# A change to a kernel

A Trainium2 kernel in raw Bass. Each change is traced through the code before it is run; then its result is given, and at the end why.

## The inputs

From the reference program:

~~~python
D_MODEL = 1024
BATCH = 1
SEQ = 256
DEPTH = 2
N_EVEN = (DEPTH + 1) // 2
N_ODD = DEPTH // 2
HEAD_DIM = 64
CONV_W = 3
A_W = D_MODEL // 2
B_W = D_MODEL - A_W
POOL_WINDOWS = (2, 4, 8, 16)
N_POOL = len(POOL_WINDOWS)
POOL_G = B_W // N_POOL
EV_IN_W = 3 * A_W + B_W
MIX_W = A_W + B_W
H_FOX = D_MODEL // (2 * HEAD_DIM)
H_MOBA = D_MODEL // (2 * HEAD_DIM)
H_ATT = H_FOX + H_MOBA
ATT_W = H_ATT * HEAD_DIM
OD_IN_W = 3 * ATT_W + H_FOX
ATTN_SCALE = HEAD_DIM ** -0.5
FOX_Q_BLOCK = 128
MOBA_BLOCK = 256
MOBA_TOPK = 3
MOBA_Q_CHUNK = 32
T5_BUCKETS = 32
T5_MAX_DIST = 128
FORGET_BIAS_INIT = 2.0
D_FF = 2816
RMS_EPS = 1e-6
GRID_W = 64
CTX_LEN = 256
N_MIXERS = 2
N_A = (DEPTH + 1) // 2
N_B = DEPTH // 2
MLA_HEADS = 8
QK_NOPE = 128
QK_ROPE = 64
V_DIM = 128
QK_DIM = QK_NOPE + QK_ROPE
Q_LORA = 384
KV_LORA = 256
ROPE_THETA = 10000.0
Q_BLOCK = 128
GM_CHUNK = 128
GM_GROUPS = 8
GM_HALF = 2 * D_MODEL
GM_GROUP_DIM = GM_HALF // GM_GROUPS
FFN_HIDDEN = 4 * D_MODEL
N_MOD = 6
def setup_inputs(seed=0):
    out = dict(first_inputs(seed))
    for name, value in second_inputs(seed + 1).items():
        if name != "x":
            out[name + "_2"] = value
    return out
def setup_inputs(seed=0):
    import zlib
    import numpy as np
    out = dict(_drawn_inputs(seed))
    spreads = {}
    factors = {'ffn_conv_b': 7.127,
     'ctx_2': 3.587,
     'norm_mix_g_2': 3.264,
     'mla_q_a_norm_2': 8.0,
     'mla_kv_a_norm_2': 8.0,
     'mla_q_norm_2': 8.0,
     'mla_k_norm_2': 8.0,
     'gm_ln_g_2': 5.544,
     'gm_ln_b_2': 24.295,
     'gm_bs_2': 5.722,
     'norm_ffn_g_2': 4.521}
    for name, (base, spread) in spreads.items():
        noise = np.random.default_rng([zlib.crc32(name.encode()), seed]).standard_normal(out[name].shape)
        drawn = base * np.exp(spread * noise) if base else spread * noise
        out[name] = jnp.asarray(drawn.astype(out[name].dtype))
    for name, factor in factors.items():
        out[name] = (out[name] * factor).astype(out[name].dtype)
    return out
~~~

## The kernel

This version passes the check below. Parts that the changes do not touch are left out, as marked.

~~~python
from contextlib import ExitStack
import concourse.bass as bass
from concourse import mybir
F32 = mybir.dt.float32
F32R = mybir.dt.float32r
ALU = mybir.AluOpType
ACT = mybir.ActivationFunctionType
AX = mybir.AxisListType
P = 128
S = 256
TT = S // P
D = 1024
# ... lines 13 to 21 left out
HEADS = 16
# ... lines 23 to 57 left out
def build(nc, I, out):
    ctx = ExitStack()
    with ctx:
# ... lines 61 to 75 left out
        st = sb("st", [P, 88])
# ... lines 77 to 110 left out
        def f_src(w, c0=0, stride=256, n=256):
            v = kview(w)
            return lambda j: v[:, :, bass.ds(val(j * stride + c0), n)]
# ... lines 114 to 123 left out
        for c0 in EV_COLS:
            add(f_src(ev_w, c0), KB, 256)
# ... lines 126 to 228 left out
        AT = group("at", "qk", "v_sb", "v_act", "z_ps", "z", "nabs", "ez", "ln", "neg", "f_ps", "f", "lbc", "s_ps", "s_sb",
                   "max", "exp", "rec", "p", "t_ps", "pt", "o_ps", "ohi", "a_ready")
        LA = group("la", "kv_sb", "q_sb", "lsq", "lrstd", "lscaled", "lt_ps", "lxf", "lhi", "l_ready", "kpe", "a_ps", "a_sq",
                   "a_ms", "a_rstd", "kn", "qpe", "kq_ps", "kq", "s_ps", "max", "exp", "rec", "p", "t_ps", "pt_a", "pt_d",
# ... lines 233 to 236 left out
        NORM = {n: k for k, n in enumerate(
            ["ev", "ffn0", "od", "ffn1", "ctx", "lat", "relu0", "gm", "relu1"])}
        H_READY = {"ffn0": 0, "od": 2, "ffn1": 4, "final": 6, "lat": 8, "relu0": 10, "gm": 12, "relu1": 14, "out": 16}
        RSTD = {n: k for k, n in enumerate(
            ["ev", "ffn0", "od", "ffn1", "ctx", "final", "lat", "relu0", "gm", "relu1"])}
        RCOL = dict({n: 2 * k for n, k in NORM.items()}, final=18)
        RESIDUAL = {n: k for k, n in enumerate(["ffn0", "od", "ffn1", "final", "relu0", "gm", "relu1", "out"])}
        MOD_COUNT = {"ctx": 1, "lat": 1, "relu0": 2, "gm": 3, "relu1": 4}
        @block.sync
        def _(sp):
# ... lines 247 to 255 left out
            def load_gated(layer, base):
# ... lines 257 to 260 left out
                with sp.Fori(0, LOOP1 - LOOP0) as i:
# ... lines 262 to 264 left out
                    for m, (src, k, n) in enumerate(views):
# ... lines 266 to 271 left out
            def load_paired(f, w, base, steps, loop0, loop1):
# ... lines 273 to 275 left out
                with sp.Fori(0, (loop1 - loop0) // 2) as i:
# ... lines 277 to 281 left out
                    for m, (src, k, n) in enumerate(views):
# ... lines 283 to 327 left out
        def _(act):
# ... lines 329 to 338 left out
            def squares(name, src):
                for t in range(TT):
# ... lines 341 to 348 left out
                    nc.scalar.activation(junk, src[:, t, :], ACT.Square, accum_out=st[:, c:c + 1]).then_inc(sq_done, 1)
# ... lines 350 to 388 left out
                split(T_EV + m + 4)
            for m in range(2):
                t = T_EV + 2 + 3 * m
                act.wait_ge(w_used, t + 1)
                nc.scalar.activation(ev_c, ps[(2 + 3 * m) % 4][:, :], ACT.Copy).then_inc(EV["gate"], 1)
                split(t + 4)
                act.wait_ge(EV["prod"], m + 1)
                for b in range(2):
                    nc.scalar.activation(ev_a[:, b, :], ev_cv[:, b, 2:258], ACT.Copy,
                                         scale=col("ev_conv_w", 8 + 2 * m + b)).then_inc(EV["tap2"], 1)
                split(t + 5)
                if m == 0:
                    act.wait_ge(EV["pool_ready"], 1)
                    nc.scalar.activation(a_hi[:, 1024:2048], wk(1024, 1024), ACT.Copy).then_inc(EV["phi"], 1)
                split(t + 6)
                act.wait_ge(EV["y"], m + 1)
                nc.scalar.activation(a_hi[:, 512 * m:512 * m + 512], ev_y, ACT.Copy).then_inc(EV["yhi"], 1)
            act.wait_ge(w_used, T_POOL + 1)
            for m in range(2):
                for g in range(2):
                    nc.scalar.activation(wk(1024 + (2 * m + g) * S, S), ps[m][:, g * S:g * S + S],
                                         ACT.Copy, scale=col("ev_pool_scale", 2 * m + g)).then_inc(EV["ybf"], 1)
            act.wait_ge(EV["ybf"], 4)
            nc.scalar.activation(a_hi[:, 1024:2048], wk(1024, 1024), ACT.Copy).then_inc(EV["ybhi"], 1)
            split(T_POOL + 4)
            for j in range(3):
                split(T_EVO + j + 4)
            f_a0 = wk(6144, 512).rearrange("p (b t) -> p b t", b=2)
            f_s, f_p = wk(6656, 512), wk(2048, 512)
            def gated(n, base):
                g = FFN[n]
                def step(j, par):
                    u = j * 4 + (base - 2) if j.c else Aff(base)
                    act.wait_ge(w_used, val(u + 1))
                    for b in range(2):
                        nc.scalar.activation(f_a0[:, b, :], ps[0][:, b * S:b * S + S], ACT.Identity,
                                             scale=vcol("ffn_conv_w", j * 2 + (n * 3 * FFB + 2 * FFB + b)),
                                             bias=vcol("ffn_conv_b", j * 2 + (n * FFB + b))).then_inc(g["a0"], 1)
                    split(u + 4)
                    act.wait_ge(g["conv"], val(j * 2 + 2))
                    nc.scalar.activation(f_s, wk(6144, 512), ACT.Silu).then_inc(g["silu"], 1)
                    split(u + 5)
                    act.wait_ge(g["prod"], val(j + 1))
                    nc.scalar.activation(a_hi[:, par * 512:par * 512 + 512], f_p, ACT.Copy).then_inc(g["ahi"], 1)
                    if j.c:
                        split(u + 6)
                        split(u + 7)
                for j in range(LOOP0):
                    step(Aff(j), j % 2)
                if n == 1:
                    squares("ctx", hs)
                with act.Fori(0, TRIPS) as i:
                    for m in range(2):
                        step(Aff(LOOP0 + m, i, 2), m)
                for j in range(LOOP1, G_STEPS):
                    step(Aff(j), j % 2)
                if n == 1:
                    gains("ctx", lambda b: mod[:, 8 + b:9 + b], lambda b: mod[:, b:b + 1])
                split(base + 4 * G_STEPS + 2)
            norm("ffn0", h, lambda b: col("ffn_norm_g", b), late=T_FFN0 + 3)
            gated(0, T_FFN0)
            norm("od", h, lambda b: col("mix_norm_g", 8 + b), late=T_QK + 3)
            for j in range(8):
                act.wait_ge(w_used, T_QK + j + 1)
                nc.scalar.activation(wk(512 * j, 512), ps[j % 4][:, :], ACT.Copy, scale=HD ** -0.5 if j < 4 else 1.0)\
                    .then_inc(AT["qk"], 1)
                split(T_QK + j + 4)
                if j == 0:
                    act.wait_ge(AT["nabs"], 1)
                    nc.scalar.activation(zf[:, 1, :], zf[:, 1, :], ACT.Exp).then_inc(AT["ez"], 1)
                    act.wait_ge(AT["ez"], 1)
                    nc.scalar.activation(zf[:, 1, :], zf[:, 1, :], ACT.Ln, bias=1.0).then_inc(AT["ln"], 1)
            at_s = wk(6144, 768).rearrange("p (b k) -> p b k", b=2)
            at_pt = wk(6912, 384)
            SEG = [(0, P), (P, 3 * P)]
            def at_exp(i):
                act.wait_ge(AT["max"], 2 * i + 2)
                src = at_s[:, i % 2, :] if i < FOX else ps[i % 2]
                for t, (c0, c1) in enumerate(SEG):
                    nc.scalar.activation(at_s[:, i % 2, c0:c1], src[:, c0:c1], ACT.Exp,
# ... lines 469 to 474 stand in the diff
            for c in range(2):
                nc.scalar.activation(wk(4096 + 512 * c, 512), ps[4 + c][:, :], ACT.Copy).then_inc(AT["v_act"], 1)
# ... lines 477 to 483 stand in the diff
                act.wait_ge(AT["o_ps"], i + 1)
                r = HD * (i % 2)
                nc.scalar.activation(a_hi3[r:r + HD, i // 2, :], ps[4 + i % 2][r:r + HD, 0:S], ACT.Copy).then_inc(AT["ohi"], 1)
            for j in range(3):
                split(T_ODO + j + 4)
            norm("ffn1", h, lambda b: col("ffn_norm_g", 8 + b), late=T_FFN1 + 3)
            gated(1, T_FFN1)
            squares("final", h)
            kva = wk(6144, KT * (KVL + ROPE)).rearrange("p (t d) -> p t d", t=KT)
            cq = wk(2048, TT * QL).rearrange("p (t d) -> p t d", t=TT)
            act.wait_ge(LA["a_ps"], 1)
            for t in range(TT):
                nc.scalar.activation(kva[:, t, :], ps[t][:, 0:KVL + ROPE], ACT.Copy).then_inc(LA["kv_sb"], 1)
            norm("lat", h, lambda b: mod[:, 24 + b:25 + b], lambda b: mod[:, 16 + b:17 + b], late=T_LA + 3)
            act.wait_ge(w_used, T_LA + 2)
            for t in range(TT):
                nc.scalar.activation(kva[:, TT + t, :], ps[6 + t][:, 0:KVL + ROPE], ACT.Copy).then_inc(LA["kv_sb"], 1)
            split(T_LA + 4)
            split(T_LA + 5)
            act.wait_ge(w_used, T_LA + 4)
            for t in range(TT):
                nc.scalar.activation(cq[:, t, :], ps[4 + t][:, 0:QL], ACT.Copy).then_inc(LA["q_sb"], 1)
            split(T_LA + 6)
            split(T_LA + 7)
            act.wait_ge(LA["kv_sb"], 4)
            act.wait_ge(LA["q_sb"], 2)
            for t in range(KT):
                nc.scalar.activation(wk(KVL * t, KVL), kva[:, t, 0:KVL], ACT.Square, accum_out=st[:, 48 + t:49 + t]).then_inc(LA["lsq"], 1)
            for t in range(TT):
                nc.scalar.activation(wk(KT * KVL + QL * t, QL), cq[:, t, :], ACT.Square, accum_out=st[:, 52 + t:53 + t]).then_inc(LA["lsq"], 1)
            for t in range(KT):
                nc.scalar.activation(wk(KT * KVL + TT * QL + ROPE * t, ROPE), kva[:, t, KVL:], ACT.Square, accum_out=st[:, 64 + t:65 + t])\
                    .then_inc(LA["lsq"], 1)
            lf_kv, lf_q = wk(4096, 1024), wk(5120, 768)
            act.wait_ge(LA["lt_ps"], 1)
            for b in range(2):
                nc.scalar.activation(lf_kv[:, 512 * b:512 * b + 512], ps[6 + b][:, :], ACT.Copy, scale=col("mla_kv_a_norm_2", b))\
                    .then_inc(LA["lxf"], 1)
            for b in range(3):
                nc.scalar.activation(lf_q[:, S * b:S * b + S], ps[5 - b // 2][:, S * (b % 2):S * (b % 2) + S], ACT.Copy,
                                     scale=col("mla_q_a_norm_2", b)).then_inc(LA["lxf"], 1)
            la_kta = [wk(512 * p, 512) for p in range(2)]
            la_ktb = [wk(1024 + 512 * p, 512) for p in range(2)]
            la_qt = [wk(2048 + 512 * p, 512) for p in range(2)]
            la_v = [v.rearrange("p (t d) -> p t d", t=KT) for v in (wk(3072, 512), wk(3584, 512), acc[:, 2, 512:1024])]
            la_p = wk(4096, 1024).rearrange("p (t k) -> p t k", t=TT)
            la_pt = wk(5120, 1024)
            la_junk = acc[:, 1, :]
            def la_values(i):
                act.wait_ge(w_used, T_HEAD + i + 1)
                for m in range(2):
                    kv2 = ps[m][:, :].rearrange("p (t d) -> p t d", t=2)
                    nc.scalar.activation(la_v[i % 3][:, 2 * m:2 * m + 2, :], kv2[:, :, NOPE:], ACT.Copy)
                for t in range(KT):
                    nc.scalar.activation(la_junk[:, NOPE * t:NOPE * t + NOPE], ps[t // 2][:, 256 * (t % 2):256 * (t % 2) + NOPE], ACT.Square,
                                         accum_out=st[:, 72 + t:73 + t]).then_inc(LA["a_sq"], 1)
                for t in range(TT):
                    nc.scalar.activation(la_junk[:, KT * NOPE + QKD * t:KT * NOPE + QKD * t + QKD], ps[2][:, QKD * t:QKD * t + QKD], ACT.Square,
                                         accum_out=st[:, 76 + t:77 + t]).then_inc(LA["a_sq"], 1)
                split(T_HEAD + i + 4)
            def la_transposed(i):
                act.wait_ge(LA["kq_ps"], i + 1)
                p = i % 2
                nc.scalar.activation(la_kta[p], ps[3][:, :], ACT.Copy, scale=col("mla_k_norm_2"))
                nc.scalar.activation(la_ktb[p][0:ROPE, :], ps[0][0:ROPE, :], ACT.Copy)
                nc.scalar.activation(la_qt[p][:, 0:S], ps[1][:, 0:S], ACT.Copy, scale=col("mla_q_norm_2"))
                nc.scalar.activation(la_qt[p][0:ROPE, S:2 * S], ps[1][0:ROPE, S:2 * S], ACT.Copy).then_inc(LA["kq"], 1)
            la_values(0)
            la_transposed(0)
            for i in range(MH + 1):
                if i:
                    act.wait_ge(LA["t_ps"], i)
                    nc.scalar.activation(la_pt[:, 0:512], ps[6][:, :], ACT.Copy).then_inc(LA["pt_a"], 1)
                if i + 1 < MH:
                    la_values(i + 1)
                if i < MH:
                    act.wait_ge(LA["max"], i + 1)
                    for t in range(TT):
                        nc.scalar.activation(la_p[:, t, :], ps[4 + t][:, :], ACT.Exp, scale=QKD ** -0.5,
                                             bias=st[:, 82 + t:83 + t], accum_out=st[:, 84 + t:85 + t]).then_inc(LA["exp"], 1)
# ... lines 564 to 593 left out
            for c in range(4):
                act.wait_ge(w_used, T_GMV + 2 * c + 2)
                for t in range(TT):
                    nc.scalar.activation(gm_v[:, t, 512 * c:512 * c + 512], ps[GM_BANK[c] + t][:, :], ACT.Gelu,
                                         accum_out=st[:, 48 + 4 * t + c:49 + 4 * t + c]).then_inc(GM["v"], 1)
# ... lines 599 to 601 left out
            for t in range(TT):
                act.wait_ge(GM["mu"], 1)
                for c in range(4):
                    junk = ps[4 + c][:, :] if t else acc[:, 3 + c // 2, 512 * (c % 2):512 * (c % 2) + 512]
                    nc.scalar.activation(junk, gm_v[:, t, 512 * c:512 * c + 512], ACT.Square,
                                         bias=st[:, 58 + t:59 + t], accum_out=st[:, 64 + 4 * t + c:65 + 4 * t + c])\
# ... lines 608 to 647 left out
        at_s = wk(6144, 768).rearrange("p (b k) -> p b k", b=2)
# ... lines 649 to 669 left out
        SEG = [(0, P), (P, 3 * P)]
        @block.vector
        def _(dve):
# ... lines 673 to 685 left out
            def scale(name, src):
                for t in range(TT):
                    dve.wait_ge(rstd_ready, 2 * RSTD[name] + t + 1)
                    c = RCOL[name] + t
                    nc.vector.tensor_scalar(hs[:, t, :], src[:, t, :], rstd[:, c:c + 1], None, ALU.mult).then_inc(hs_ready, 1)
# ... lines 691 to 703 left out
            def residual(name, last, gate=None):
                for t in range(TT):
# ... lines 706 to 709 left out
                    for c in range(2):
                        hv = h[:, t, 512 * c:512 * c + 512]
                        part = ps[4 + 2 * t + c][:, :]
                        if gate is not None:
                            tmp = wk(6144 + 512 * c, 512)
                            chain(nc.vector.tensor_tensor(tmp, part, gate[:, 512 * c:512 * c + 512], ALU.mult))
# ... lines 716 to 718 left out
            def ada(s, slot, kb, also=None):
# ... lines 720 to 722 left out
                if also is not None:
                    nc.vector.scalar_tensor_tensor(acc[:, also, :], tile, cs[:, bass.ds(val(kb + 8), 1)], acc[:, also, :],
                                                   ALU.mult, ALU.add)
                nc.vector.scalar_tensor_tensor(acc[:, slot, :], tile, cs[:, bass.ds(val(kb), 1)], acc[:, slot, :],
                                               ALU.mult, ALU.add).then_inc(side_used, 1)
# ... lines 728 to 732 left out
            def gain_cols(dst, sums, layer, comp, g):
                chain(shift_cols(dst, sums, layer, comp))
                return nc.vector.scalar_tensor_tensor(mod[:, dst:dst + 8], mod[:, dst:dst + 8], 1.0, g, ALU.add, ALU.mult)
# ... lines 736 to 761 left out
            for g in range(4):
                nc.vector.tensor_tensor(ev_p[:, g, 0:16], sums[g][:, 16:32], pool_tab[:, g, :], ALU.mult)
                last = nc.vector.scalar_tensor_tensor(ev_p[:, g, 16:S], sums[g][:, 32:272], 1.0 / (2 << g),
                                                      ev_u[:, g, 32:272], ALU.mult, ALU.subtract)
            chain(last)
            nc.vector.tensor_tensor(ev_p[:, :, 0:16], ev_p[:, :, 0:16], ev_u[:, :, 16:32], ALU.subtract).then_inc(EV["pool_ready"], 1)
            for m in range(2):
                t = T_EV + 2 + 3 * m
                dve.wait_ge(EV["gate"], m + 1)
                dve.wait_ge(w_used, t + 2)
                nc.vector.tensor_tensor(ev_cv[:, :, 2:258], ps[(3 + 3 * m) % 4][:, :].rearrange("p (b t) -> p b t", b=2),
                                        ev_c, ALU.mult).then_inc(EV["prod"], 1)
                split(t + 4)
                dve.wait_ge(EV["tap2"], 2 * m + 2)
                for tap, done in ((1, EV["tap1"]), (0, EV["conv"])):
                    for b in range(2):
                        av = ev_a[:, b * S:b * S + S]
                        nc.vector.scalar_tensor_tensor(av, ev_cv[:, b, tap:tap + S], col("ev_conv_w", 4 * tap + 2 * m + b),
                                                       av, ALU.mult, ALU.add).then_inc(done, 1)
                    dve.wait_ge(done, 2 * m + 2)
                split(t + 5)
                if m == 0:
                    dve.wait_ge(EV["phi"], 1)
                    nc.vector.tensor_tensor(a_lo[:, 1024:2048], wk(1024, 1024), a_hi[:, 1024:2048].bitcast(F32), ALU.subtract)\
                        .then_inc(EV["pool_a"], 1)
                dve.wait_ge(w_used, t + 3)
                nc.vector.tensor_tensor(ev_y, ps[(4 + 3 * m) % 4][:, :], ev_a, ALU.mult).then_inc(EV["y"], 1)
                split(t + 6)
                dve.wait_ge(EV["yhi"], m + 1)
                c = slice(512 * m, 512 * m + 512)
                nc.vector.tensor_tensor(a_lo[:, c], ev_y, a_hi[:, c].bitcast(F32), ALU.subtract).then_inc(EV["a_ready"], 1)
            dve.wait_ge(EV["ybhi"], 1)
            nc.vector.tensor_tensor(a_lo[:, 1024:2048], wk(1024, 1024), a_hi[:, 1024:2048].bitcast(F32), ALU.subtract)\
                .then_inc(EV["a_ready"], 1)
            split(T_POOL + 4)
            dve.wait_ge(rows_ps, 1)
            nc.vector.tensor_copy(bias_rows, ps[2][0:8, 0:511]).then_inc(rows_sb, 1)
            for j in range(3):
                split(T_EVO + j + 4)
            residual("ffn0", T_FFN0 - 1)
            def gated(n, base):
                g = FFN[n]
                def step(j, par, units):
                    u = j * 4 + (base - 2) if j.c else Aff(base)
                    dve.wait_ge(g["a0"], val(j * 2 + 2))
                    for shift, done in ((1, g["tap"]), (2, g["conv"])):
                        for b in range(2):
                            av = f_a0[:, b, shift:S]
                            tap = 2 - shift
                            nc.vector.scalar_tensor_tensor(av, ps[0][:, b * S:b * S + S - shift],
                                                           vcol("ffn_conv_w", j * 2 + (n * 3 * FFB + tap * FFB + b)),
                                                           av, ALU.mult, ALU.add).then_inc(done, 1)
                        if shift == 1:
                            dve.wait_ge(done, val(j * 2 + 2))
                    split(u + 4)
                    dve.wait_ge(g["silu"], val(j + 1))
                    dve.wait_ge(w_used, val(u + 2))
                    nc.vector.tensor_tensor(f_p, ps[1][:, :], f_s, ALU.mult).then_inc(g["prod"], 1)
                    split(u + 5)
                    dve.wait_ge(g["ahi"], val(j + 1))
                    c = slice(par * 512, par * 512 + 512)
                    nc.vector.tensor_tensor(a_lo[:, c], f_p, a_hi[:, c].bitcast(F32), ALU.subtract).then_inc(g["a_ready"], 1)
                    if units:
                        kb = j - LOOP0
                        if n == 0:
                            ada(kb * 2 + U_FFN0, 0, kb, 2)
                            ada(kb * 2 + (U_FFN0 + 1), 1, kb, 3)
                        else:
                            for c in range(4):
                                ada(kb * 4 + (U_FFN1 + c), c, kb)
                    if j.c:
                        split(u + 6)
                        split(u + 7)
                for j in range(LOOP0):
                    step(Aff(j), j % 2, False)
                if n == 1:
                    scale("ctx", hs)
                dve.wait_ge(acc_zero, n + 1)
                dve.wait_ge(cs_ready, 1)
                with dve.Fori(0, TRIPS) as i:
                    for m in range(2):
                        step(Aff(LOOP0 + m, i, 2), m, True)
                for j in range(LOOP1, G_STEPS):
                    step(Aff(j), j % 2, False)
                if n == 1:
                    take("ctx")
                residual("od" if n == 0 else "final", base + 4 * G_STEPS - 1)
# ... lines 849 to 854 stand in the diff
                nc.vector.tensor_tensor(a_lo3[r:r + HD, i // 2, :], ps[4 + i % 2][r:r + HD, 0:S],
                                        a_hi3[r:r + HD, i // 2, :].bitcast(F32), ALU.subtract).then_inc(AT["a_ready"], 1)
            def at_decay(i):
                dve.wait_ge(AT["neg"], 1)
                dve.wait_ge(rows_out, 16)
                for t in range(TT):
                    nc.vector.tensor_scalar(at_l[:, i % 2, t, :], ones, zf[:, 3, 8 * t + i:8 * t + i + 1], None, ALU.mult)\
                        .then_inc(AT["lbc"], 1)
            def at_scores(i):
                dve.wait_ge(AT["s_ps"], i + 1)
                s, bank = at_s[:, i % 2, :], ps[i % 2]
                if i < FOX:
                    if i == 0:
                        dve.wait_ge(AT["f"], 1)
                    f = [zf[:, 4, 8 * t + i:8 * t + i + 1] for t in range(TT)]
                    nc.vector.scalar_tensor_tensor(s[:, 0:P], bank[:, 0:P], f[0], causal, ALU.add, ALU.add).then_inc(AT["s_sb"], 1)
                    nc.vector.tensor_scalar(s[:, P:2 * P], bank[:, P:2 * P], f[1], None, ALU.add).then_inc(AT["s_sb"], 1)
                    nc.vector.scalar_tensor_tensor(s[:, 2 * P:3 * P], bank[:, 2 * P:3 * P], f[1], causal, ALU.add, ALU.add)\
                        .then_inc(AT["s_sb"], 1)
                    dve.wait_ge(AT["s_sb"], 3 * i + 3)
                else:
                    s = bank
                for t, (c0, c1) in enumerate(SEG):
                    c = 32 + 4 * (i % 2) + t
                    nc.vector.tensor_reduce(st[:, c:c + 1], s[:, c0:c1], AX.X, ALU.max, negate=True).then_inc(AT["max"], 1)
            norm("od", h, late=T_QK + 3)
            dve.wait_ge(ada_ps, 1)
            g_mix = vec[:, ROW["norm_mix_g_2"]:ROW["norm_mix_g_2"] + 8]
            shift_cols(0, ps[4][:, 16:24], 0, 0)
            gain_cols(8, ps[4][:, 24:32], 0, 1, g_mix)
            shift_cols(16, ps[4][:, 0:8], 0, 0)
            gain_cols(24, ps[4][:, 8:16], 0, 1, g_mix).then_inc(mod_ready, 1)
            dve.wait_ge(in_small, 16 * 5)
            dve.wait_ge(AT["z_ps"], 1)
            for t in range(TT):
                nc.vector.tensor_tensor(zf[:, 0, 8 * t:8 * t + 8], ps[7][:, 8 * t:8 * t + 8], bf[:, :], ALU.add).then_inc(AT["z"], 1)
            dve.wait_ge(AT["z"], 2)
            chain(nc.vector.tensor_scalar(zf[:, 2, :], zf[:, 0, :], 0.0, None, ALU.min))
            nc.vector.scalar_tensor_tensor(zf[:, 1, :], zf[:, 2, :], 2.0, zf[:, 0, :], ALU.mult, ALU.subtract).then_inc(AT["nabs"], 1)
            split(T_QK + 4)
            dve.wait_ge(AT["ln"], 1)
            nc.vector.tensor_tensor(zf[:, 3, :], zf[:, 1, :], zf[:, 2, :], ALU.subtract).then_inc(AT["neg"], 1)
            for j in range(1, 4):
# ... lines 898 to 924 stand in the diff
                if i == 1:
                    split(T_V + 7)
            at_out(HEADS - 1)
            for j in range(3):
                split(T_ODO + j + 4)
            residual("ffn1", T_FFN1 - 1)
            norm("ffn1", h, late=T_FFN1 + 3)
            gated(1, T_FFN1)
            dve.wait_ge(side_full[U_BC1 % SLOTS], 16 * (U_BC1 // SLOTS + 1))
            for t in range(TT):
                dve.wait_ge(rstd_ready, 2 * RSTD["final"] + t + 1)
                final = nc.vector.scalar_tensor_tensor(h[:, t, :], h[:, t, :], rstd[:, 18 + t:19 + t],
                                                       side[:, U_BC1 % SLOTS, :], ALU.mult, ALU.mult)
                final.then_inc(h_ready, 1)
            norm("lat", h, late=T_LA + 3)
            for j in range(4, 8):
                split(T_LA + j)
            dve.wait_ge(LA["lrstd"], 1)
            for t in range(KT):
                nc.vector.tensor_scalar(kva[:, t, 0:KVL], kva[:, t, 0:KVL], rstd[:, 20 + t:21 + t], None, ALU.mult)\
                    .then_inc(LA["lscaled"], 1)
            for t in range(TT):
                nc.vector.tensor_scalar(cq[:, t, :], cq[:, t, :], rstd[:, 24 + t:25 + t], None, ALU.mult).then_inc(LA["lscaled"], 1)
            dve.wait_ge(ada_ps, 2)
            g_ffn = vec[:, ROW["norm_ffn_g_2"]:ROW["norm_ffn_g_2"] + 8]
            shift_cols(32, ps[4][:, 0:8], 0, 3).then_inc(side_used, 1)
            gain_cols(40, ps[4][:, 8:16], 0, 4, g_ffn).then_inc(mod_ready, 1)
            gate_rows(0, (2, 3), U_BC1 + 1)
            gate_rows(4, (0, 1), U_BC1 + 2)
            dve.wait_ge(LA["kv_sb"], 4)
            chain(nc.vector.tensor_tensor(la_kpe, kva[:, :, KVL:], pe_g[:, 1:2, :].to_broadcast([P, KT, ROPE]), ALU.mult))
            def turn(x):
                v = [y.rearrange("p t (a s c) -> p t a s c", a=2, s=2) for y in (x, la_rot, sin)]
                for s in range(2):
                    last = nc.vector.tensor_tensor(v[1][:, :, :, s, :], v[0][:, :, :, 1 - s, :], v[2][:, :, :, s, :], ALU.mult)
                chain(last)
                chain(nc.vector.tensor_tensor(x, x, cos, ALU.mult))
                return nc.vector.tensor_tensor(x, x, la_rot, ALU.add)
            chain(turn(la_kpe[:, TT:KT, :]))
            dve.wait_ge(LA["lxf"], 5)
            nc.vector.tensor_copy(xn_hi[:, 0:1024], lf_kv).then_inc(LA["lhi"], 1)
            nc.vector.tensor_copy(xn_hi[:, 1024:1792], lf_q).then_inc(LA["lhi"], 1)
            dve.wait_ge(LA["lhi"], 2)
            nc.vector.tensor_tensor(xn_lo[:, 0:1024], lf_kv, xn_hi[:, 0:1024].bitcast(F32), ALU.subtract).then_inc(LA["l_ready"], 1)
            nc.vector.tensor_tensor(xn_lo[:, 1024:1792], lf_q, xn_hi[:, 1024:1792].bitcast(F32), ALU.subtract)\
                .then_inc(LA["l_ready"], 1)
            def la_normed(i):
                dve.wait_ge(LA["a_rstd"], i + 1)
                for m in range(2):
                    kv2 = ps[m][:, :].rearrange("p (t d) -> p t d", t=2)
                    r = rstd[:, 28 + 2 * m:30 + 2 * m].unsqueeze(2).to_broadcast([P, 2, NOPE])
                    nc.vector.tensor_tensor(la_kn[:, 2 * m:2 * m + 2, 0:NOPE], kv2[:, :, 0:NOPE], r, ALU.mult)
                nc.vector.tensor_tensor(la_kn[:, :, NOPE:], la_kpe, rstd[:, 28:32].unsqueeze(2).to_broadcast([P, KT, ROPE]),
                                        ALU.mult).then_inc(LA["kn"], 1)
                for t in range(TT):
                    last = nc.vector.tensor_scalar(la_qn[:, t, :], ps[2][:, QKD * t:QKD * t + QKD], rstd[:, 32 + t:33 + t],
                                                   None, ALU.mult)
                chain(last)
                qpe = la_qn[:, :, NOPE:]
                chain(nc.vector.tensor_tensor(qpe, qpe, pe_g[:, 0:1, :].to_broadcast([P, TT, ROPE]), ALU.mult))
                turn(qpe).then_inc(LA["qpe"], 1)
            la_normed(0)
            split(T_HEAD + 4)
            for i in range(MH + 1):
                if i:
                    dve.wait_ge(LA["t_ps"], i)
                    nc.vector.tensor_copy(la_pt[:, 512:1024], ps[7][:, :]).then_inc(LA["pt_d"], 1)
                if i < MH:
                    dve.wait_ge(LA["s_ps"], i + 1)
                    for t in range(TT):
                        last = nc.vector.tensor_reduce(st[:, 80 + t:81 + t], ps[4 + t][:, :], AX.X, ALU.max, negate=True)
                    chain(last)
                    nc.vector.tensor_scalar(st[:, 82:84], st[:, 80:82], QKD ** -0.5, None, ALU.mult).then_inc(LA["max"], 1)
                if i + 1 < MH:
                    la_normed(i + 1)
                if i:
                    dve.wait_ge(LA["ohi"], i)
                    nc.vector.tensor_tensor(a_lo3[:, i - 1, :], ps[6][:, 0:S], a_hi3[:, i - 1, :].bitcast(F32), ALU.subtract)\
                        .then_inc(LA["a_ready"], 1)
                if i < MH:
                    dve.wait_ge(LA["exp"], 2 * i + 2)
                    nc.vector.reciprocal(st[:, 86:88], st[:, 84:86]).then_inc(LA["rec"], 1)
                    dve.wait_ge(LA["rec"], i + 1)
                    for t in range(TT):
                        nc.vector.tensor_scalar(la_p[:, t, :], la_p[:, t, :], st[:, 86 + t:87 + t], None, ALU.mult)\
# ... lines 1010 to 1015 left out
            def relu(n, base):
                g = RELU[n]
                def step(j, par, units):
                    f = j * 2 + (base - 1) if j.c else Aff(base)
                    dve.wait_ge(g["relu"], val(j + 1))
                    nc.vector.tensor_tensor(r_s[par], r_r, r_r, ALU.mult).then_inc(g["sq"], 1)
# ... lines 1022 to 1066 left out
            chain(nc.vector.tensor_reduce(st[:, 56:58], st[:, 48:56].rearrange("p (t c) -> p t c", t=TT), AX.X, ALU.add))
            nc.vector.tensor_scalar(st[:, 58:60], st[:, 56:58], -1.0 / GMH, None, ALU.mult).then_inc(GM["mu"], 1)
            dve.wait_ge(GM["mu"], 1)
            dve.wait_ge(GM["sq"], 8)
            nc.vector.tensor_reduce(st[:, 60:62], st[:, 64:72].rearrange("p (t c) -> p t c", t=TT), AX.X, ALU.add)\
                .then_inc(GM["norm"], 1)
            dve.wait_ge(GM["rstd"], 1)
            def gm_norm(q):
# ... lines 1075 to 1079 left out
                for t in range(TT):
                    last = nc.vector.scalar_tensor_tensor(vv[t], vv[t], st[:, 58 + t:59 + t], gain, ALU.add, ALU.mult)
# ... lines 1082 to 1086 left out
                for t in range(TT):
                    last = nc.vector.scalar_tensor_tensor(vv[t], vv[t], rstd[:, 36 + t:37 + t], shift, ALU.mult, ALU.add)
# ... lines 1089 to 1096 left out
            def gm_step(j, par, blocks=(), more=True):
# ... lines 1098 to 1110 left out
                nc.vector.tensor_tensor(gm_t[par], gm_t[par], gm_u, ALU.mult).then_inc(GM["prod"], 1)
# ... lines 1112 to 1114 left out
                for n, kb in enumerate(blocks):
# ... lines 1116 to 1144 left out
        def _(pe):
# ... lines 1146 to 1160 left out
            def t_tile(t, blocks, first, last, x=(a_hi3, a_lo3), free=True, bank0=4, n=D, done=None, ends=False, fresh=None):
# ... lines 1162 to 1167 left out
                for at, (m, tt) in enumerate(order):
# ... lines 1169 to 1173 left out
                    for x_part, w_part in ((xh, 0), (xh, 1), (xl, 0)):
                        for c, (c0, cn) in enumerate(cuts):
                            w = parts(t.c % SLOTS, m * n + c0, cn)[w_part]
# ... lines 1177 to 1194 left out
            def columns(slot, bank, c0):
                for b in range(8):
                    last = nc.tensor.matmul(ps[bank][:, c0 + b:c0 + b + 1], acc[:, slot, b * P:b * P + P], ones[:, 0:1],
# ... lines 1198 to 1291 left out
            def at_scores(i):
                r, b, o = HD * (i % 2), i // 2, ps[i % 2]
                fox = i < FOX
                if 2 <= i < FOX + 2:
                    pe.wait_ge(AT["s_sb"], 3 * (i - 2) + 3)
                elif i >= 2:
                    pe.wait_ge(AT["exp"], 2 * (i - 2) + 2)
                if i == FOX:
                    pe.wait_ge(bias_in, 48)
                q, k = at_qk[r:r + HD, b, :], at_qk[r:r + HD, 8 + b, :]
                nc.tensor.matmul(o[:, 0:P], q[:, 0:P], k[:, 0:P], start=True, stop=False)
                if fox:
                    pe.wait_ge(AT["lbc"], 2 * i + 2)
                    nc.tensor.matmul(o[:, 0:P], at_l[:, i % 2, 0, :], tri_ones[:, 0:P], start=False, stop=True)
                else:
                    nc.tensor.matmul(o[:, 0:P], flip, t5_bias[:, i - FOX, 0:P], start=False, stop=True)
                nc.tensor.matmul(o[:, P:3 * P], q[:, P:S], k, start=True, stop=False)
                if fox:
                    nc.tensor.matmul(o[:, P:3 * P], at_l[:, i % 2, 0, :], tri_ones, start=False, stop=False)
                    last = nc.tensor.matmul(o[:, 2 * P:3 * P], at_l[:, i % 2, 1, :], tri_ones[:, 0:P], start=False, stop=True)
                else:
                    last = nc.tensor.matmul(o[:, P:3 * P], flip, t5_bias[:, i - FOX, P:3 * P], start=False, stop=True)
                last.then_inc(AT["s_ps"], 1)
            pe.wait_ge(AT["qk"], 8)
            at_scores(0)
            at_scores(1)
# ... lines 1318 to 1323 left out
            for i in range(HEADS):
                pe.wait_ge(AT["p"], 2 * i + 2)
                pv = at_s[:, i % 2, :]
# ... lines 1327 to 1329 left out
                if i + 2 < HEADS:
                    at_scores(i + 2)
# ... lines 1332 to 1338 left out
            pe.wait_ge(AT["a_ready"], HEADS)
# ... lines 1340 to 1401 left out
            def la_scores(i):
                q = la_qt[i % 2]
                pe.wait_ge(LA["kq"], i + 1)
                if i:
                    pe.wait_ge(LA["exp"], 2 * i)
# ... lines 1407 to 1528 left out
        def _(pool):
# ... lines 1530 to 1534 left out
            def root(c0, n, parts):
                at = c0
                for c, m, count in parts:
                    chain(nc.gpsimd.tensor_scalar(rs[:, at:at + m], st[:, c:c + m], 1.0 / count, EPS, ALU.mult, ALU.add))
                    at += m
                return nc.gpsimd.tensor_tensor(rstd[:, c0:c0 + n], rs[:, c0:c0 + n], half[:, 0:n], ALU.pow)
# ... lines 1541 to 1586 left out
            for t, (c0, c1) in enumerate(SEG):
                src = bass.AP(scratch.tensor, P - P * t, [[1, P], [512, 8], [1, c1 - c0]])
                pool.dma_start(t5_bias[:, :, c0:c1], src).then_inc(bias_in, 16)
            for c in range(SLOTS):
                side_load(U_FFN1 + c, ada_view(0, 2 + c, 0))
            pool.wait_ge(AT["a_ready"], HEADS)
# ... lines 1593 to 1607 left out
            for i in range(MH):
                pool.wait_ge(LA["a_sq"], 6 * i + 6)
                chain(nc.gpsimd.tensor_tensor(rs[:, 28:32], st[:, 72:76], st[:, 64:68], ALU.add))
                chain(nc.gpsimd.tensor_scalar(rs[:, 28:32], rs[:, 28:32], 1.0 / QKD, EPS, ALU.mult, ALU.add))
                chain(nc.gpsimd.tensor_scalar(rs[:, 32:34], st[:, 76:78], 1.0 / QKD, EPS, ALU.mult, ALU.add))
# ... lines 1613 to 1618 left out
            for c, name in enumerate(("gm_ln_g_2", "gm_ln_b_2")):
# ... lines 1620 to 1623 left out
            for c, name in enumerate(("gm_ln_g_2", "gm_ln_b_2")):
# ... lines 1625 to 1694 left out
~~~

## The check

Each version is built for the chip and then run in the instruction-level simulator with its race detector on. The run must end, and the outputs must be finite and agree with the reference within bounds. A version can fail by a data race, a semaphore race, a deadlock, NaN or inf, wrong values, a read of memory that it has not written, or a refusal by the build. The simulator fills memory that was never written with NaN and refuses most reads of bytes that still belong to an earlier tile.

## Change 1, to the kernel above

~~~diff
--- before.py
+++ after.py
@@ -469,6 +469,7 @@
                                          bias=st[:, 32 + 4 * (i % 2) + t:33 + 4 * (i % 2) + t],
                                          accum_out=st[:, 34 + 4 * (i % 2) + t:35 + 4 * (i % 2) + t]).then_inc(AT["exp"], 1)
             at_exp(0)
+            at_exp(1)
             for j in range(3):
                 split(T_V + j + 4)
             act.wait_ge(w_used, T_V + 4)
@@ -477,7 +478,7 @@
             for i in range(HEADS):
                 act.wait_ge(AT["t_ps"], i + 1)
                 nc.scalar.activation(at_pt, ps[2 + i % 2][:, 0:384], ACT.Copy).then_inc(AT["pt"], 1)
-                if i + 1 < HEADS:
+                if i and i + 1 < HEADS:
                     at_exp(i + 1)
                 if i == 1:
                     split(T_V + 7)
@@ -849,6 +850,16 @@
                 split(base + 4 * G_STEPS + 2)
             norm("ffn0", h, late=T_FFN0 + 3)
             gated(0, T_FFN0)
+            def at_probs(i):
+                dve.wait_ge(AT["exp"], 2 * i + 2)
+                c = 34 + 4 * (i % 2)
+                one_over = 40 + 2 * (i % 2)
+                nc.vector.reciprocal(st[:, one_over:one_over + 2], st[:, c:c + 2]).then_inc(AT["rec"], 1)
+                dve.wait_ge(AT["rec"], i + 1)
+                for t, (c0, c1) in enumerate(SEG):
+                    nc.vector.tensor_scalar(at_s[:, i % 2, c0:c1], at_s[:, i % 2, c0:c1],
+                                            st[:, one_over + t:one_over + t + 1], None, ALU.mult)\
+                        .then_inc(AT["p"], 1)
             def at_out(i):
                 dve.wait_ge(AT["ohi"], i + 1)
                 r = HD * (i % 2)
@@ -898,27 +909,24 @@
                 split(T_QK + j + 4)
             dve.wait_ge(AT["f_ps"], 1)
             nc.vector.tensor_scalar(zf[:, 4, :], ps[6][:, 0:16], -1.0, None, ALU.mult).then_inc(AT["f"], 1)
+            at_decay(0)
+            at_decay(1)
             for j in range(4, 8):
                 split(T_QK + j + 4)
-            at_decay(0)
-            at_decay(1)
             at_scores(0)
+            at_scores(1)
+            at_probs(0)
             for j in range(3):
                 split(T_V + j + 4)
             dve.wait_ge(w_used, T_V + 4)
             for c in range(2):
                 nc.vector.tensor_copy(at_v[:, 1, 512 * c:512 * c + 512], ps[6 + c][:, :]).then_inc(AT["v_sb"], 1)
             for i in range(HEADS):
-                dve.wait_ge(AT["exp"], 2 * i + 2)
-                c = 34 + 4 * (i % 2)
-                nc.vector.reciprocal(st[:, 40:42], st[:, c:c + 2]).then_inc(AT["rec"], 1)
-                dve.wait_ge(AT["rec"], i + 1)
-                for t, (c0, c1) in enumerate(SEG):
-                    nc.vector.tensor_scalar(at_s[:, i % 2, c0:c1], at_s[:, i % 2, c0:c1], st[:, 40 + t:41 + t], None, ALU.mult)\
-                        .then_inc(AT["p"], 1)
+                if i:
+                    at_probs(i)
                 if i + 2 < FOX:
                     at_decay(i + 2)
-                if i + 1 < HEADS:
+                if i and i + 1 < HEADS:
                     at_scores(i + 1)
                 if i:
                     at_out(i - 1)
~~~

### Trace

1. Hunks in order.
 - ACT: `at_exp(1)` is added after `at_exp(0)`. It touches `at_s` slot 1, `st` 36..39, `max` and `exp`.
 - ACT loop: the guard becomes `if i and i + 1 < HEADS`, so trip 0 has no exp.
 - DVE: new `at_probs(i)`, whose reciprocals go to `st` 40:42 or 42:44. It touches `rec`, `p` and `at_s`.
 - DVE: `at_decay(0)`, `at_decay(1)` move ahead of four splits (`at_l`, `lbc`). `at_scores(1)` and `at_probs(0)` move ahead of the V splits and copies.
 - DVE loop: trip 0 drops probs and scores. Later trips call `at_probs(i)`.

2. Call counts. ACT runs exp 0 and 1, then trips 1..14 run 2..15, so each head comes once and in order. DVE runs scores 0 and 1, then trips 1..14 give 2..15. Probs are 0, then 1..15. Decays are 0 and 1, then trips 0..5 give 2..7. Final totals: `exp` 32, `max` 32, `rec` 16, `p` 32, `lbc` 16, `s_sb` 24. No call is lost or doubled.

3. Can the prologue deadlock? PE issues `at_scores(0)` and `at_scores(1)` after `pe.wait_ge(AT["qk"], 8)`. They need `lbc` 2 and 4, which the two early decays supply. Neither waits on `s_sb` or `exp`, because i is below 2. DVE `at_scores(1)` waits for `s_ps` 2 and then gives `s_sb` 6 and `max` 4. ACT `at_exp(0)` needs `max` 2 and `at_exp(1)` needs `max` 4. DVE `at_probs(0)` needs `exp` 2, which ACT gives before reaching its V splits. No cycle exists among these calls.

4. Do QK tiles need a split now behind a decay? Splits up to `T_QK + 7` are issued by the DVE loop over `range(1, 4)` and the earlier split, before the decays. The splits for j = 4..7 follow them and reach `T_QK + 11`. The eight QK tiles therefore do not need the delayed ones. The decays wait on `neg`, made earlier on DVE, and on `rows_out` 16. The Pool lines that issue `rows_out` are left out. `rows_sb` is incremented long before, and PE could not consume the V tiles until these waits passed in the earlier order either. No printed dependency leads from `rows_out` to a later split.

5. Is `at_l` free that early? Its declaration is left out. At the new place DVE has passed `ada_ps` 1, `f_ps` 1, its `norm("od")` and all of `gated(0)`. The decays also keep their own `rows_out` wait. In the earlier order `at_l` was already written before the V projection, so it cannot share the operand that both projections read. The ACT copies overlapping the move write `wk(512 * j, 512)`, the live `at_qk`, which `at_scores` reads together with `at_l`. They cannot share bytes either. `zf[:, 3, ...]` is complete by the wait on `neg`. Nothing printed contradicts the move.

6. First trips of the loop. DVE trip 0 issues `at_decay(2)`, taking `lbc` to 6. PE trip 0 passes `p` 2, issues its transposes, and then `at_scores(2)` needs `s_sb` 3 and `lbc` 6, both present. ACT trip 0 copies `at_pt` on `t_ps` 1 and waits for `o_ps` 1, with no wait on new scores. DVE trip 1 takes probs 1 (`exp` 4, from the prologue), decay 3, scores 2 (`s_ps` 3), then `at_out(0)` (`ohi` 1). ACT trip 1 needs `t_ps` 2, reached after `p` 4, and its `at_exp(2)` needs `max` 6 from DVE scores 2. The chain advances.

7. Does `at_s` get overwritten too soon? Slot 1 in the prologue is `wk` 6528..6911. `at_qk` fills 0..4095, the V values 4096..6143 and `at_pt` 6912..7295, so V work does not meet it. Earlier tenants `f_a0` and `f_s` finished before the norm. DVE scores 2 rewrites slot 0, which the transposes of head 0 read. It waits for `s_ps` 3, set by a matmul issued after those transposes. The Trainium skill's TensorE page says MATMULs start and complete in program order, so the reads are over. Middle trip 7: scores 8 writes no slot; `at_exp(8)` writes slot 0 after `max` 18, hence after `s_ps` 9, behind the transposes of head 6.

8. Statistics columns. Head 0 uses 32..35 and head 1 uses 36..39, so having both in flight is disjoint. Scores 2 rewrites 32 and 33 after probs 0 waited for `exp` 2, which covers the bias read. `at_exp(2)` rewrites the sums in 34 and 35 after `max` 6, which follows DVE's reciprocal of head 0 and its `rec` wait. Columns 42 and 43 lie within the 88 of `st`. Norm columns end at 19 on the printed `RCOL` map and the LA and GM uses start at 48. The reciprocals are written and waited for through `rec` before `tensor_scalar` reads them, which is the semaphore the Vector page asks for on a same-engine scalar operand.

9. PSUM banks. DVE scores 1 reads `ps[1]` while PE may run V into 4..7, the banks that the four V copies read. PE scores 3 writes `ps[1]` only after `s_sb` 6, which follows DVE's three reads. PE scores 2 on `ps[0]` has the same guard with 3. `ps[6]` holds the f result; DVE reads it before the split for `T_V`, as before, so V cannot overwrite it first. Is `ps[4]` or `ps[5]` exposed by earlier probs? The product of head 2 follows `p` 6, which follows probs 2 on DVE, issued after `at_out(0)`. `chain` aside, the DVE queue is strict FIFO and `at_out(0)` is followed by waited instructions in probs 2. Transposes of head 1 go to `ps[3]`, whose QK reader is covered by `qk` 8.

10. `at_pt` is a single buffer. ACT rewrites it for head 1 only after `act.wait_ge(AT["o_ps"], 1)` in trip 0, so the early exp does not loosen it.

11. Counter ambiguity. `exp` may now reach 4 while DVE waits for 2, and `max` may reach 4 while ACT waits for 2. Each semaphore has one incrementing engine, and ACT and DVE queues are strict FIFO, so thresholds 2 and 4 name definite instructions. This closes.

12. Last trips. ACT trip 14 runs exp 15 and trip 15 none. DVE trip 14 runs scores 15, trip 15 runs probs 15 and `at_out(14)`, then `at_out(HEADS - 1)`. PE trip 15 waits for `p` 32, which is reached. Values are unchanged: the same formulas with another reciprocal column.

13. Weighing: no fault was found. The riskiest new access is DVE's early write of `at_s` slot 1 alongside V, closed by the disjoint `wk` ranges and `s_ps` 2. The residual risk is the unseen placement of `at_l` and the unseen Pool lines before `rows_out`. The forecast is that the version passes.

Verdict before the run: it passes the check (chance of passing: 90 in 100).

### Result

The version passed the check.

## Why change 1 passed

A near version failed with a data race:

~~~text
RaceCondition: Single-core race (core 0)
WRITE(st) without proper synchronization with prior op READ(st) which is DVE instruction #266, but this WRITE is only synchronized with DVE instructions through #265.
Prior Instruction I-2309 : DVE TensorScalarPtr wait:S[at_rec]>=1 out=[dt.float32@work_set+6144:[[7424, 128], [1, 128]]] in=[dt.float32@work_set+6144:[[7424, 128], [1, 128]], dt.float32@st_set+40:[[88, 128], [1, 1]]] op0=AluOpType.mult reverse0=False op1=AluOpType.bypass reverse1=False apply_transpose=False is_tensor_scalar_addr=False is_scalar_tensor_tensor=False is_tensor_tensor_scan=False negate_second_output=False  update:S[at_p]++1
[cut]
~~~

From that version to this one:

~~~diff
--- before.py
+++ after.py
@@ -854,8 +854,10 @@
                 dve.wait_ge(AT["exp"], 2 * i + 2)
                 c = 34 + 4 * (i % 2)
-                nc.vector.reciprocal(st[:, 40:42], st[:, c:c + 2]).then_inc(AT["rec"], 1)
+                one_over = 40 + 2 * (i % 2)
+                nc.vector.reciprocal(st[:, one_over:one_over + 2], st[:, c:c + 2]).then_inc(AT["rec"], 1)
                 dve.wait_ge(AT["rec"], i + 1)
                 for t, (c0, c1) in enumerate(SEG):
-                    nc.vector.tensor_scalar(at_s[:, i % 2, c0:c1], at_s[:, i % 2, c0:c1], st[:, 40 + t:41 + t], None, ALU.mult)\
+                    nc.vector.tensor_scalar(at_s[:, i % 2, c0:c1], at_s[:, i % 2, c0:c1],
+                                            st[:, one_over + t:one_over + t + 1], None, ALU.mult)\
                         .then_inc(AT["p"], 1)
             def at_out(i):
~~~

The weak spot is the reciprocal pair. `at_exp(1)` now runs in the prologue on `max` 4, counted before `at_probs(0)`. So `exp` 4 no longer proves that head 0's `tensor_scalar` reads are over. In the old order scores 1 followed those reads on DVE, and `max` 4 then `exp` 4 covered them.

The near version kept one pair, `st[:, 40:42]`. Its message gives the prior read as #266, the head 0 multiply reading `st_set+40` after `at_rec` 1, with DVE synchronized only through #265. The writer is cut; likely it is head 1's reciprocal, #265 being head 0's.

Here `one_over = 40 + 2 * (i % 2)` sends head 1 to 42:44. Column 40:42 returns at head 2, whose reciprocal waits for `exp` 6. That needs `max` 6, then `s_ps` 3, and PE issues scores 2 after `pe.wait_ge(AT["p"], 2 * i + 2)` with i = 0. `p` 2 counts both head 0 multiplies. The same chain serves every later head: `exp` 2i+2 rests on `p` 2i-2.

The rule, as the message puts it for this DVE pair: the write needs a synchronization covering the earlier same-engine read. Queue order alone did not satisfy the checker.

On a chip. No chip run of this version is shown, and a pass in the simulator leaves that open.

The trace in hindsight. The forecast was right. Step 8 came nearest, giving the heads separate columns, but it checked the reuse of 32 to 35 and not of 40:42 at head 2; the chain through `p` 2 was left unstated. Step 13 ranked `at_s` slot 1 as riskiest; the near run points to the reciprocal columns.

Before the change the splits to `T_QK + 11` stood ahead of `at_decay(0)`, so those splits did not wait for `rows_out`.

Steps 6, 7 and 9 rested on PE transpose and product lines left out; steps 4 and 5 on the unseen Pool wait and `at_l` placement. The pass settles these doubts for the simulator.

To carry over. When software pipelining moves the next head's producer ahead of the current head's reads, check each small scratch column reused between heads for a semaphore chain that still covers the last read, and follow it to the column's next reuse.
